# A change to a kernel

A Trainium2 kernel in raw Bass. Each change is traced through the code before it is run; then its result is given, and at the end why.

## The inputs

From the reference program:

~~~python
D_MODEL = 1024
BATCH = 1
SEQ = 256
DEPTH = 1
HEAD_DIM = 64
N_SWA_HEADS = 8
N_SWA_KV = 2
WINDOW = 128
BLOCK = 128
N_DSA_HEADS = 4
N_IDX_HEADS = 4
IDX_DIM = 64
TOPK_MAX = 256
N_MEM_HEADS = 4
MEM_LEN = 256
N_BRANCH = 3
D_FF = 4 * D_MODEL
ROPE_THETA = 10000.0
EPS = 1e-6
SWA_WIDTH = N_SWA_HEADS * HEAD_DIM
SWA_KV_WIDTH = N_SWA_KV * HEAD_DIM
DSA_WIDTH = N_DSA_HEADS * HEAD_DIM
MEM_WIDTH = N_MEM_HEADS * HEAD_DIM
IN_SPLITS = (SWA_WIDTH, SWA_KV_WIDTH, SWA_KV_WIDTH,
             DSA_WIDTH, HEAD_DIM, HEAD_DIM,
             N_IDX_HEADS * IDX_DIM, IDX_DIM, N_IDX_HEADS,
             MEM_WIDTH, N_BRANCH * D_MODEL)
D_IN = sum(IN_SPLITS)
DEPTH_2 = 2
N_A_LAYERS = DEPTH_2 // 2
N_B_LAYERS = DEPTH_2 - N_A_LAYERS
DN_ALPHA = (2.0 * DEPTH_2) ** 0.25
DN_BETA = (8.0 * DEPTH_2) ** -0.25
LN_EPS = 1e-5
FFN_DIM = int(math.ceil(8 * D_MODEL / 3 / 256)) * 256
SGU_HIDDEN = 4 * D_MODEL
SGU_HALF = SGU_HIDDEN // 2
SGU_GROUPS = 8
SGU_CHUNK = 128
N_HEADS = 16
def setup_inputs(seed=0):
    out = dict(first_inputs(seed))
    for name, value in second_inputs(seed + 1).items():
        if name != "x":
            out[name + "_2"] = value
    return out
def setup_inputs(seed=0):
    import zlib
    import numpy as np
    out = dict(_drawn_inputs(seed))
    spreads = {}
    factors = {'g_mix': 3.291,
     'b_gate': 8.0,
     'sinks': 23.624,
     'g_mem': 8.0,
     'g_mlp': 3.131,
     'g_final': 2.758,
     'rel_table_2': 4.062,
     'sgu_ln_g_2': 8.0,
     'sgu_ln_b_2': 51.02,
     'sgu_b_s_2': 4.737,
     'cmp_b1_2': 22.891}
    for name, (base, spread) in spreads.items():
        noise = np.random.default_rng([zlib.crc32(name.encode()), seed]).standard_normal(out[name].shape)
        drawn = base * np.exp(spread * noise) if base else spread * noise
        out[name] = jnp.asarray(drawn.astype(out[name].dtype))
    for name, factor in factors.items():
        out[name] = (out[name] * factor).astype(out[name].dtype)
    return out
~~~

## The kernel

This version passes the check below. Parts that the changes do not touch are left out, as marked.

~~~python
from contextlib import ExitStack
import numpy as np
import concourse.bass as bass
from concourse import mybir
F32 = mybir.dt.float32
I32 = mybir.dt.int32
BF16 = mybir.dt.bfloat16
F32R = mybir.dt.float32r
ACT = mybir.ActivationFunctionType
ALU = mybir.AluOpType
AX = mybir.AxisListType
P = 128
S = 256
NB = S // P
D = 1024
KT = D // P
HD = 64
UNIT = 2048
UC = UNIT // KT
SLOTS = 3
# ... lines 21 to 26 left out
BODY = 6
NEG = -1e30
GONE = -3e38
RMS_EPS, LN_EPS = 1e-6, 1e-5
ALPHA = (2.0 * 2) ** 0.25
# ... lines 32 to 37 stand in the diff
R_COLS = T_QM * P
MLP_CHUNKS = 4 * D // UC
FFN = 2816
FFN_CHUNKS = FFN // UC
# ... lines 42 to 52 left out
MLP_BODY, FFN_BODY = 3, 2
# ... lines 54 to 61 left out
def plan_units():
    u = [("proj", i) for i in range(N_PROJ)] + [("memkv", i) for i in range(2)]
# ... lines 64 to 95 left out
def plan_tiles():
# ... lines 97 to 99 left out
    def half_norm(n, b):
        return [("n", n, b, h) for h in range(2)]
    def shared_norm(n, units):
        (a, b) = units
        return (half_norm(n, 0) + [("n", n, 1, 0), a + (0,), b + (0,), ("n", n, 1, 1), a + (1,), b + (1,)])
    def ffn(f):
        first = [("f", f, 0, t) for t in range(2)]
        rest = [(kind, f, c, t) for c in range(1, FFN_CHUNKS) for kind in ("a1", "a3") for t in range(2)]
        if f in TOK:
            n = TOK[f]
            return (half_norm(n, 0) + [("n", n, 1, 0), first[0], ("n", n, 1, 1), first[1]] + rest[0:2] + [("ht", f)]
                    + rest[2:])
        return first + rest
    def mix(steps):
        out = []
        for s in steps:
            if s[0] == "G":
                out += [("g", 2 * s[1] + s[2])]
            elif s[0] == "T":
# ... lines 119 to 127 stand in the diff
    names += [("mw", j) for j in range(KT // 2)] + [("mg", ft) for ft in range(KT)]
    names += norm(2)
    names += [("m", 0), ("hm", 0), ("m", 1), ("rel",), ("hm", 1)]
    names += [("ma", c, f) for c in range(2, MLP_CHUNKS) for f in range(2)]
# ... lines 132 to 247 left out
TILES = plan_tiles()
# ... lines 249 to 255 left out
def rounded_rows(n, b, h):
    at = 4 * n + 2 * b + h
    return at if at else 1
# ... lines 259 to 279 left out
def two_blocks(nc, t, out):
    ctx = ExitStack()
    with ctx:
# ... lines 283 to 289 left out
        def sem(name):
            return ctx.enter_context(nc.semaphore(name))
# ... lines 292 to 296 left out
        ring = sb("ring", [P, SLOTS, UNIT])
        resid = sb("resid", [P, NB, D])
        xn = sb("xn", [P, NB, D])
        hT = sb("hT", [P, 2, KT, S], F32R)
        hT_hi, hT_lo = hT[:, 0], hT[:, 1]
# ... lines 302 to 305 left out
        with nc.sbuf_tensor("shared_rows", [P, 3 * MLP_BODY * 512], F32) as shared_rows:
# ... lines 307 to 328 left out
        stats = sb("stats", [P, NB, 4, 6])
        mv = sb("mv", [P, NB, 2])
        msq = sb("msq", [P, NB])
# ... lines 332 to 349 left out
        trig = sb("trig", [P, 2, NB, 32])
        ang = sb("ang", [P, 4, NB, 32])
# ... lines 352 to 366 left out
        memt = take(at, NB, D, of=shared_rows)
# ... lines 368 to 382 left out
        proj = take(at, NB, C_GATE)
# ... lines 384 to 430 left out
        hi_ready = sem("hi_ready")
        split_ready = sem("split_ready")
        hT_rounded = sem("hT_rounded")
# ... lines 434 to 440 stand in the diff
        mem_in, ident_in, const_in, vec_in, rel_in, sink_ld, pos_in = (
            sem(n) for n in ("mem_in", "ident_in", "const_in", "vec_in", "rel_in", "sink_ld", "pos_in"))
        fills = sem("fills")
# ... lines 444 to 450 left out
        var_ready, sd_ready, xn_ready = sem("var_ready"), sem("sd_ready"), sem("xn_ready")
        ht_rounded = sem("ht_rounded")
        angle_ready, trig_ready = sem("angle_ready"), sem("trig_ready")
# ... lines 454 to 480 left out
        def tile_ready(eng, name):
            eng.wait_ge(tile_done, TILES[name][2] + 1)
            return bank_of(name)
        def tile_copied(eng, name):
            eng.wait_ge(tile_read[TILES[name][0]], TILES[name][1] + 1)
# ... lines 486 to 499 left out
        def halves(q, n):
            place = split_slot(q)
            if place == EXTRA:
                return [r.rearrange("p k s -> p (k s)")[:, 0:n] for r in both_two]
            if place == IN_ARENA:
                return [old_rows[:, part, 0:n] for part in range(2)]
            at = split_shift(q)
            return [split[:, place, part, at:at + n] for part in range(2)]
# ... lines 508 to 565 left out
        def _(sp):
            for h in range(2):
                sp.dma_start(resid[:, 0, h * 512:(h + 1) * 512], t["x"][0, 0:P, h * 512:(h + 1) * 512]
                             ).then_inc(x_in[0][h], 16)
# ... lines 570 to 600 left out
            def load(name):
                u = UNITS[name]
                if u >= SLOTS:
                    sp.wait_ge(split_ready, AHEAD + SPLITS[ORDER[u - SLOTS]] + 1)
                if name[0] == "pdm":
                    for j, w in enumerate((t["w_proj_dsa"][0], t["w_proj_mem"][0])):
                        sp.dma_start(ring[:, u % SLOTS, j * D:(j + 1) * D].rearrange("p (k c) -> p k c", k=2),
                                     w.rearrange("(k p) c -> p k c", p=P)[:, :, name[1] * 512:(name[1] + 1) * 512]
                                     ).then_inc(arrived[u % SLOTS], 16)
                    return
                src = source(name)
                n = src.shape[1] * src.shape[2]
                dst = ring[:, u % SLOTS, 0:n].rearrange("p (k c) -> p k c", k=src.shape[1])
                sp.dma_start(dst, src).then_inc(arrived[u % SLOTS], 16)
# ... lines 615 to 617 left out
            def load_loop(first, turns, sources, between=None):
# ... lines 619 to 622 left out
                for name in ORDER[u + 1:u + BODY]:
                    load(name)
                with sp.Fori(1, turns) as i:
                    for k, src in enumerate(sources):
                        s = (u + k) % SLOTS
                        view = src(i)
                        dst = ring[:, s, :].rearrange("p (k c) -> p k c", k=view.shape[1])
                        split = sp.snap(i * BODY + (AHEAD + q + k - SLOTS + 1))
                        sp.wait_ge(split_ready, split)
                        sp.dma_start(dst, view).then_inc(arrived[s], 16)
            def column(w, c):
                return lambda i: w[:, :, bass.ds(sp.snap(i * (c[0] * UC) + c[1] * UC), UC)]
            def rows(w, c):
                return lambda i: w[bass.ds(sp.snap(i * c[0] + c[1]), 1)].rearrange("r p k c -> (r p) k c")
            def second_cmp():
                sp.wait_ge(cmp_used, 1)
                load_cmp(1, 0)
                sp.wait_ge(tile_done, TILES[("cr", 0)][2] + 1)
                load_cmp(1, 1)
            def ffn(f):
                load(("w1", f, 0))
                load(("w3", f, 0))
# ... lines 645 to 649 left out
                load(("w2", f, FFN_CHUNKS - 1))
            def some(kind, n):
                for i in range(n):
                    load((kind, i))
            def load_half(u, h):
                dst = ring[:, u, h * 4 * UC:(h + 1) * 4 * UC].rearrange("p (k c) -> p k c", k=4)
                sp.dma_start(dst, source(("proj", u))[:, 4 * h:4 * h + 4, :]).then_inc(arrived[u] if h else first_in[u], 16)
            load_half(0, 0)
            load_half(0, 1)
# ... lines 659 to 671 stand in the diff
            some("pswa", 2)
            some("pdm", 2)
            some("wout", 4)
            load(("mu", 0))
# ... lines 676 to 679 left out
            load(("md", MLP_CHUNKS - 1))
# ... lines 681 to 685 left out
            for i in KV_ORDER[0:4]:
                load(("kv", i))
# ... lines 688 to 690 left out
            for i in KV_ORDER[4:]:
                load(("kv", i))
            ffn(2)
            load(("qg", 0))
# ... lines 695 to 697 left out
            def store(b, h, q0=0, q1=2):
                cols = slice(h * 512 + q0 * 256, h * 512 + q1 * 256)
                sp.wait_ge(out_ready[b][h], q1 if (b, h) == (1, 1) else 1)
                sp.dma_start(out[0, b * P:(b + 1) * P, cols], resid[:, b, cols]).then_inc(stored, 16)
# ... lines 702 to 707 left out
        def _(pe):
# ... lines 709 to 721 left out
            def have(name):
                if name in SPLITS:
                    pe.wait_ge(split_ready, AHEAD + SPLITS[name] + 1)
# ... lines 725 to 816 left out
            def first_units(n, units, open_place, done, hidden=None, same_bank=False):
# ... lines 818 to 833 left out
                def rounded(b, h):
                    pe.wait_ge(hT_rounded, rounded_rows(n, b, h))
# ... lines 836 to 916 left out
            def proj_unit(i, b, norm=None, **extra):
                have(("proj", i))
                n = min(UC, C_GATE - i * UC)
                o = open_tile(("p", i, b))
                up_tok_split(o[:, 0:n], parts(("proj", i), KT), n, b, norm, **extra).then_inc(tile_done, 1)
                owed[0] += b
            def some_products(o, u, b, w, a, ks, start=False, stop=False):
                unit = parts(("proj", u), KT)
                for k in ks:
                    ins = mm(o[:, 0:UC], both_hT[a][:, k, b * P:(b + 1) * P], two_streams(unit[w][:, k, :]),
# ... lines 927 to 934 left out
            for h in range(2):
                turn_rows(0, 0, h)
            keep_warm(WARM_FIRST)
# ... lines 938 to 949 stand in the diff
            tile_copied(pe, ("n", 0, 0, 1))
            some_products(o, 0, 0, 0, 1, half[1])
            pe.wait_ge(first_part, 1)
            some_products(o, 0, 0, 1, 0, range(4, 6))
            have(("proj", 0))
# ... lines 955 to 962 left out
            for h in range(2):
                pe.wait_ge(hT_rounded, rounded_rows(0, 1, h))
# ... lines 965 to 972 left out
            have(("proj", 1))
            for w, a in ((0, 0), (0, 1), (1, 0)):
                ins = some_products(o1, 1, 0, w, a, half[1], stop=w == 1)
            ins.then_inc(tile_done, 1)
# ... lines 977 to 984 stand in the diff
                        settle(turn(o[:, k * N_VEC:(k + 1) * N_VEC], vec_rows[:, k * P:(k + 1) * P], N_VEC))
                    turn(o[:, V_B1:V_B1 + 4], b1_rows, 4)
                    turn(o[:, V_PE:V_PE + 32], pe_rows, 32).then_inc(tile_done, 1)
# ... lines 988 to 1004 left out
            for i in range(-(-N_TURN // 2)):
                o = open_tile(("turn", i))
                for j in range(2 * i, min(2 * i + 2, N_TURN)):
                    for b in range(NB):
                        src = roped[:, b, j * P:(j + 1) * P] if j < T_QM else \
                            proj[:, b, C_QM + (j - T_QM) * P:C_QM + (j - T_QM + 1) * P]
                        ins = turn(o[:, ((j % 2) * NB + b) * P:((j % 2) * NB + b + 1) * P], src)
# ... lines 1012 to 1024 left out
                tiles = [open_pair(("I", 2 * half + a)) for a in range(2)]
# ... lines 1026 to 1115 left out
            def split_in_turn(first, k, i, tiles):
                q = SPLITS[first] + k
                pe.wait_ge(split_ready, i * BODY + (AHEAD + q + 1))
                return [r.rearrange("p (k c) -> p k c", k=tiles) for r in halves(q + BODY, UNIT)]
            def mlp(n):
# ... lines 1121 to 1157 left out
                turns = (MLP_CHUNKS - 1) // MLP_BODY
# ... lines 1159 to 1177 left out
            def ffn(f, between=None):
# ... lines 1179 to 1244 left out
                turns = (FFN_CHUNKS - 1) // FFN_BODY
# ... lines 1246 to 1386 left out
            for b in range(NB):
                pe.wait_ge(hT_rounded, rounded_rows(7, b, 0))
# ... lines 1389 to 1396 left out
            for b in range(NB):
                pe.wait_ge(hT_rounded, rounded_rows(7, b, 1))
# ... lines 1399 to 1532 left out
        def _(act):
            link = chained(act, act_step)
            act.dma_start(g_mix_rows[GAIN_ROW:GAIN_ROW + 1, :], t["g_mix"]).then_inc(g_mix_in, 16)
            def round_unit(name, i=None, offset=0):
# ... lines 1537 to 1546 left out
                act.activation(halves(q if i is None else q + BODY, n)[0], ring[:, u % SLOTS, 0:n],
                               ACT.Copy).then_inc(hi_ready, 1)
            def round_next(name, k):
                round_unit(ORDER[UNITS[name] + k])
            def deviation(n, b):
                act.wait_ge(var_ready, NB * n + b + 1)
                src = msq[:, b:b + 1] if n < 4 else mv[:, b, 1:2]
                act.activation(sd[:, b:b + 1], src, ACT.Sqrt,
                               bias=eps[:, 0:1] if n < 4 else eps[:, 1:2]).then_inc(sd_ready, 1)
            def load_table(func):
                act.activation(table[:], eps[:, 0:1], func)
            def round_turned(n, b, hs=range(2)):
                hi = two[:, 0] if n == 1 else hT_hi
                for h in hs:
                    o = tile_ready(act, ("n", n, b, h))
                    act.activation(hi[:, 4 * h:4 * h + 4, b * P:(b + 1) * P],
                                   o[:, :].rearrange("p (k s) -> p k s", k=4), ACT.Copy).then_inc(hT_rounded, 1)
            def scale_second_half(n):
                src, dst = resid[:, 0, 512:1024], (xn if n == 2 else resid)[:, 0, 512:1024]
                if n < 4:
                    act.wait_ge(rstd_ready, shared_at(n))
                    act.activation(dst, src, ACT.Copy, scale=rstd[:, 0:1]).then_inc(rows_scaled, 1)
# ... lines 1569 to 1571 left out
                link(act.activation(shift[:], minus_mean[:], ACT.Copy, scale=rstd[:, 0:1]))
                act.activation(dst, src, ACT.Identity, bias=shift[:, 0:1], scale=rstd[:, 0:1]).then_inc(rows_scaled, 1)
            def shared_norm(n, between, following, then=None):
                load_table(ACT.Sqrt)
                deviation(n, 0)
                scale_second_half(n)
                round_turned(n, 0, (0,))
                round_unit(between)
                round_turned(n, 0, (1,))
                deviation(n, 1)
                if following:
                    load_table(following)
                round_turned(n, 1, (0,))
                if then:
                    then()
                round_turned(n, 1, (1,))
            def copy_tile(name, dst, cols=S):
                o = tile_ready(act, name)
                act.activation(dst, o[:, 0:cols], ACT.Copy).then_inc(frees(name), 1)
            def copy_streams(name, dst, cols=S, scale=1.0):
                o = tile_ready(act, name)
                act.activation(in_order(dst), from_streams(o[:, 0:cols]), ACT.Copy, scale=scale).then_inc(frees(name), 1)
            act.wait_ge(fills, 1)
            load_table(ACT.Sqrt)
            deviation(0, 0)
            def round_half(u, h):
                hi, _ = halves(u, UNIT)
                cols = slice(h * 4 * UC, (h + 1) * 4 * UC)
                act.wait_ge(arrived[u] if h else first_in[u], 16)
                act.activation(hi[:, cols], ring[:, u, cols], ACT.Copy).then_inc(hi_ready if h else first_hi[u], 1)
            def copy_proj(i, b):
                n = min(UC, C_GATE - i * UC)
                copy_streams(("p", i, b), proj[:, b, i * UC:i * UC + n], n)
            def second_rows_deviation():
                act.wait_ge(x_in[1][0], 16)
# ... lines 1607 to 1614 stand in the diff
            round_turned(0, 1, (0,))
            round_half(1, 1)
            round_turned(0, 1, (1,))
            copy_proj(0, 0)
            round_unit(("proj", 2))
            copy_proj(0, 1)
# ... lines 1621 to 1639 stand in the diff
            for b in range(NB):
                copy_streams(("mv", b), vm[:, b, :])
            round_unit(("gate", 2))
            def gate(i, f):
                f += 2 * i
                o = tile_ready(act, ("g", f))
                row = (f % 8) * N_VEC + V_BG + f // 8
                act.activation(in_order(gate_tile(f)), from_streams(o[:, 0:S]), ACT.Tanh, scale=0.5,
# ... lines 1648 to 1655 left out
            def exps(n):
# ... lines 1657 to 1660 left out
                for k, tile in enumerate(attention(n)):
                    s = probs_of(n)[:, k, 0:tile[2]]
                    ins = act.activation(s, s, ACT.Exp, bias=neg_max[:, m, k:k + 1], accum_out=row_sum[:, m, k:k + 1])
                ins.then_inc(exp_ready, 1)
            def copy_probs(n):
                tiles = attention(n)
                for p in range(4):
                    o = tile_ready(act, ("T", n, p))
# ... lines 1669 to 1672 left out
                    src = o[:, :].rearrange("p (a s) -> p a s", a=2)[:, :, 0:w]
                    act.activation(dst, src, ACT.Copy).then_inc(frees(("T", n, p)), 1)
            def copy_out(n):
                act.wait_ge(pv_done, 4 * n + 4)
                dst, src = out_place(n, 0)
                act.activation(dst, src, ACT.Copy).then_inc(o_rounded, 1)
# ... lines 1679 to 1693 left out
            for ft in range(KT):
                act.wait_ge(merged_raw, ft + 1)
                act.activation(hT_hi[:, ft, :], gate_tile(ft), ACT.Copy, scale=0.5).then_inc(merged_rounded, 1)
# ... lines 1697 to 1703 left out
            def mlp():
                first = ("mu", 1)
                turns = (MLP_CHUNKS - 1) // MLP_BODY
# ... lines 1707 to 1730 left out
            def ffn(f, following, between=None):
# ... lines 1732 to 1769 left out
                turns = (FFN_CHUNKS - 1) // FFN_BODY
# ... lines 1771 to 1793 left out
            def gelu_v(i, b):
                o = tile_ready(act, ("sv", i, b))
                act.activation(in_order(vtok[:, b, i * UC:(i + 1) * UC]), from_streams(o[:, 0:S]), ACT.Gelu).then_inc(frees(("sv", i, b)), 1)
# ... lines 1797 to 1886 left out
            act.activation(in_order(nsa_gT), from_streams(o[0:3 * NH, 0:S]), ACT.Tanh, scale=0.5).then_inc(frees(("qg",)), 1)
            def queries(i):
                copy_streams(("q", i), qT[:, i, :], scale=HD ** -0.5)
            def pair_exps(i, pairs=range(4)):
                m = i % PROBS
                for p in pairs:
                    act.wait_ge(score_taken, 4 * i + p + 1)
                    for k in (2 * p, 2 * p + 1):
                        s = prob[pair_place(i)][:, k, 0:P * (p // 2 + 1)]
                        ins = act.activation(s, s, ACT.Exp, bias=neg_max[:, m, k:k + 1], scale=-1.0,
                                             accum_out=row_sum[:, m, k:k + 1])
# ... lines 1898 to 1914 left out
            def round_attended(i):
# ... lines 1916 to 1918 left out
                act.activation(hT_hi[:, i, :], o[:, 0:S], ACT.Copy).then_inc(attended_rounded, 1)
# ... lines 1920 to 1964 left out
            act.activation(r, r, ACT.Identity, bias=last_shift[:, 0:1], scale=rstd[:, 0:1]).then_inc(last_centred, 1)
            deviation(9, 1)
            act.wait_ge(out_ready[1][1], 2)
            act.dma_start(out[0, P:2 * P, 768:1024], resid[:, 1, 768:1024]).then_inc(stored, 16)
        @block.vector
        def _(dve):
            link = chained(dve, dve_step)
            dve.sem_inc(split_ready, AHEAD)
            def angles():
# ... lines 1974 to 1976 left out
                for b in range(NB):
                    ins = dve.tensor_scalar(ang[:, 0, b, :], freq, pos_f[:, b:b + 1], None, ALU.mult)
                link(ins)
                magic = 1.5 * 2.0 ** 23
                link(dve.tensor_scalar(ang[:, 1], ang[:, 0], 1.0 / (2 * np.pi), magic, ALU.mult, ALU.add))
                link(dve.tensor_scalar(ang[:, 1], ang[:, 1], magic, None, ALU.subtract))
                rest = 2 * np.pi
                for k in range(4):
                    part = float(np.round(rest * 2.0 ** (5 + 8 * k)) / 2.0 ** (5 + 8 * k)) if k < 3 else float(np.float32(rest))
                    rest -= part
                    link(dve.scalar_tensor_tensor(out=ang[:, 0], in0=ang[:, 1], scalar=-part, in1=ang[:, 0],
                                                  op0=ALU.mult, op1=ALU.add))
                pi = float(np.nextafter(np.float32(np.pi), np.float32(0)))
                link(dve.tensor_scalar(ang[:, 2], ang[:, 0], pi, -pi, ALU.min, ALU.max))
                link(dve.scalar_tensor_tensor(out=ang[:, 1], in0=ang[:, 2], scalar=-1.0, in1=ang[:, 2],
                                              op0=ALU.mult, op1=ALU.max))
                dve.tensor_scalar(ang[:, 3], ang[:, 1], -1.0, float(np.pi / 2), ALU.mult, ALU.add).then_inc(angle_ready, 1)
            def low_unit(name, i=None, offset=0):
                u, q = UNITS[name] + offset, SPLITS[name] + offset
                dve.wait_ge(hi_ready, (0 if i is None else i * BODY) + (q + 1))
                if i is None and SPLIT_NAMES[q - 1] in BY_POOL:
                    dve.wait_ge(split_ready, AHEAD + q)
                n = width(name)
                hi, lo = halves(q if i is None else q + BODY, n)
                dve.tensor_tensor(lo, ring[:, u % SLOTS, 0:n], hi.bitcast(F32), ALU.subtract).then_inc(split_ready, 1)
            def low_next(name, k):
                low_unit(ORDER[UNITS[name] + k])
            def begin_low(name):
                u, q = UNITS[name], SPLITS[name]
                dve.wait_ge(hi_ready, q + 1)
                n = BEGUN_BY_DVE[name] * UC
# ... lines 2008 to 2018 stand in the diff
                                         in1=mv[:, b, 1:2], op0=ALU.mult, op1=ALU.add).then_inc(var_ready, 1)
            def scale_rows(n, b):
                dve.wait_ge(sd_ready, NB * n + b + 1)
                link(dve.reciprocal(rstd[:, b:b + 1], sd[:, b:b + 1]))
                for h in range(2):
                    cols = slice(h * 512, (h + 1) * 512)
                    if n == 0:
                        dve.wait_ge(g_mix_ready, h + 1)
                    dve.scalar_tensor_tensor(out=xn[:, b, cols], in0=(memt if n else resid)[:, b, cols],
                                             scalar=rstd[:, b:b + 1], in1=gain_bc[:, cols] if n else acc[h][:, :],
                                             op0=ALU.mult, op1=ALU.mult).then_inc(xn_ready, 1)
            def low_half(u):
                dve.wait_ge(first_hi[u], 1)
                hi, lo = (r[:, 0:4 * UC] for r in halves(u, UNIT))
                dve.tensor_tensor(lo, ring[:, u, 0:4 * UC], hi.bitcast(F32), ALU.subtract).then_inc(first_lo[u], 1)
            def add_rows(n, b, h):
# ... lines 2035 to 2038 left out
                r = resid[:, b, h * 512:(h + 1) * 512].rearrange("p (t c) -> p t c", t=2)
                link(dve.scalar_tensor_tensor(out=r, in0=r, scalar=ALPHA if n >= 4 else 1.0,
                                              in1=from_streams(acc[2 * b + h][:, :]), op0=ALU.mult, op1=ALU.add))
            def add_stats(b, h):
                link(dve.bn_stats(stats[:, b, h, :], resid[:, b, h * 512:(h + 1) * 512]))
# ... lines 2044 to 2046 left out
            def statistics(n, b):
                ins = dve.bn_aggr(mv[:, b, :], stats[:, b, 0:2, :])
                if n < 4:
                    link(ins)
                    ins = dve.scalar_tensor_tensor(out=msq[:, b:b + 1], in0=mv[:, b, 0:1], scalar=mv[:, b, 0:1],
                                                   in1=mv[:, b, 1:2], op0=ALU.mult, op1=ALU.add)
                ins.then_inc(var_ready, 1)
                if b == 0:
                    dve.wait_ge(gb_in, gain_loads(n))
            def make_rows(n, b, h):
                dst = xn if n == 2 else resid
                cols = slice(h * 512, (h + 1) * 512)
                r, d = resid[:, b, cols], dst[:, b, cols]
                if n < 4:
                    link(dve.tensor_tensor(d, r, gain_bc[:, cols], ALU.mult))
                else:
                    if h == 0:
                        dve.wait_ge(var_ready, NB * n + b + 1)
                    link(dve.scalar_tensor_tensor(out=d, in0=r, scalar=mv[:, b, 0:1], in1=gain_bc[:, cols],
                                                  op0=ALU.subtract, op1=ALU.mult))
# ... lines 2067 to 2075 left out
                    ins = dve.tensor_scalar(d, d, rstd[:, b:b + 1], None, ALU.mult)
                else:
                    ins = dve.scalar_tensor_tensor(out=d, in0=d, scalar=rstd[:, b:b + 1], in1=bias_bc[:, cols],
                                                   op0=ALU.mult, op1=ALU.add)
# ... lines 2080 to 2086 stand in the diff
                o = tile_ready(dve, name)
                place = (slice(None), slice(4 * h, 4 * h + 4), slice(b * P, (b + 1) * P))
                hi, lo = (two[:, 0], two[:, 1]) if n == 1 else (hT_hi, hT_lo)
                dve.tensor_tensor(lo[place], o[:, :].rearrange("p (k s) -> p k s", k=4),
                                  hi[place].bitcast(F32), ALU.subtract).then_inc(frees(name), 1)
            def shared_norm(n, between):
# ... lines 2093 to 2097 left out
                low_turned(n, 0, 0)
# ... lines 2099 to 2101 left out
                low_turned(n, 0, 1)
                make_rows(n, 1, 1)
                low_turned(n, 1, 0)
                if n == 2:
                    low_unit(between)
                low_turned(n, 1, 1)
                if n != 2:
                    low_unit(between)
            dve.memset(one_row[0:GAIN_ROW], 0.0).then_inc(g_mix_zeroed, 1)
            dve.memset(one_row[GAIN_ROW:GAIN_ROW + 1], 1.0).then_inc(g_mix_zeroed, 1)
# ... lines 2112 to 2122 stand in the diff
            dve.wait_ge(hi_ready, 2)
            dve.wait_ge(first_lo[1], 1)
            dve.wait_ge(split_ready, AHEAD + 1)
# ... lines 2126 to 2149 stand in the diff
            half_bias = colv[:, 0:KT * N_VEC]
            link(dve.tensor_scalar(half_bias, half_bias, 0.5, None, ALU.mult))
            dve.sem_inc(cols_ready, 1)
            low_unit(("memkv", 0))
            dve.wait_ge(trig_ready, 1)
            def rope(c0, nh, places):
                v = proj[:, :, c0:c0 + nh * HD].rearrange("p b (h e) -> p b h e", e=HD)
                x1, x2 = v[:, :, :, 0:32], v[:, :, :, 32:64]
                sin, cos = (trig[:, i].unsqueeze(2).to_broadcast([P, NB, nh, 32]) for i in range(2))
# ... lines 2159 to 2163 left out
                for half, (a, b, op) in enumerate(((0, 1, ALU.subtract), (2, 3, ALU.add))):
# ... lines 2165 to 2171 left out
            for b in range(NB):
                tile_copied(dve, ("p", (C_VS - 1) // UC, b))
            link(rope(C_QS, 10, [(0, 4, qs[:, :, :, 0, :]), (4, 4, qs[:, :, :, 1, :]), (8, 2, heads(T_KS, 2))]))
            low_unit(("memkv", 1))
            for b in range(NB):
                tile_copied(dve, ("p", (C_VD - 1) // UC, b))
# ... lines 2178 to 2180 left out
            for b in range(NB):
                tile_copied(dve, ("p", N_PROJ - 1, b))
# ... lines 2183 to 2213 left out
            def maxima(n, half):
                m = prob_place(n)
                if half == 0 and prob_held(n) is not None:
                    dve.wait_ge(tile_done, TILES[("T", prob_held(n), 3)][2] + 1)
                tiles = attention(n)
                for p in both(n, half):
# ... lines 2220 to 2222 left out
                    for a in range(2):
                        k = 2 * p + a
                        _, _, w, addend, scale, first = tiles[k][:6]
# ... lines 2226 to 2247 left out
            def low_out(n):
                dve.wait_ge(o_rounded, n + 1)
                hi, src = out_place(n, 0)
                lo, _ = out_place(n, 1)
                dve.tensor_tensor(lo, src, hi.bitcast(F32), ALU.subtract).then_inc(o_read, 1)
# ... lines 2253 to 2290 left out
            def low_merged(ft):
                dve.wait_ge(merged_rounded, ft + 1)
                dve.scalar_tensor_tensor(out=hT_lo[:, ft, :], in0=gate_tile(ft), scalar=0.5,
                                         in1=hT_hi[:, ft, :].bitcast(F32), op0=ALU.mult,
                                         op1=ALU.subtract).then_inc(merged_ready, 1)
# ... lines 2296 to 2303 left out
            for ft in range(KT):
# ... lines 2305 to 2308 left out
                dve.sem_inc(frees(("mg", ft)), 1)
# ... lines 2310 to 2321 left out
            def split_hidden(tile, at_hid):
                raw, hi, lo = (x.rearrange("p f s -> p (f s)") if len(x.shape) == 3 else x for x in at_hid)
                dve.tensor_copy(hi, raw).then_inc(hid_rounded, 1)
                dve.wait_ge(hid_rounded, tile)
                return dve.tensor_tensor(lo, raw, hi.bitcast(F32), ALU.subtract)
            def mlp():
# ... lines 2328 to 2364 left out
                def low_hidden(c):
                    o = tile_ready(dve, ("hm", c))
                    dve.wait_ge(ht_rounded, c + 1)
                    dve.tensor_tensor(hid_lo[:, c].rearrange("p f s -> p (f s)"), o[:, :],
                                      hid_hi[:, c].rearrange("p f s -> p (f s)").bitcast(F32),
                                      ALU.subtract).then_inc(frees(("hm", c)), 1)
                    tile_copied(dve, ("hm", c))
                    dve.sem_inc(hid_ready, 1)
                turns = (MLP_CHUNKS - 1) // MLP_BODY
# ... lines 2374 to 2401 left out
            def ffn(f, following):
# ... lines 2403 to 2412 left out
                def low_hidden():
                    o = tile_ready(dve, ("ht", f))
                    dve.wait_ge(ht_rounded, 2 + sorted(TOK).index(f) + 1)
                    dve.tensor_tensor(hid_lo[:, 0].rearrange("p f s -> p (f s)"), o[:, :],
                                      hid_hi[:, 0].rearrange("p f s -> p (f s)").bitcast(F32),
                                      ALU.subtract).then_inc(frees(("ht", f)), 1)
                    tile_copied(dve, ("ht", f))
                    dve.sem_inc(hid_ready, 1)
# ... lines 2421 to 2496 left out
                turns = (FFN_CHUNKS - 1) // FFN_BODY
# ... lines 2498 to 2524 left out
            def v_stats(b):
# ... lines 2526 to 2529 left out
                dve.bn_aggr(mv[:, b, :], stats[:, b, :, :]).then_inc(sgu_var, 1)
# ... lines 2531 to 2581 left out
            for s in range(2):
                tile_copied(dve, ("kT", s, 1))
                dve.wait_ge(k_swapped[s], 32)
                for g in range(NG):
                    for odd in range(2):
                        part = slice(64 * odd, 64 * odd + 64)
                        src = keys(s, g % 2 != odd)[part, g // 2, :]
# ... lines 2589 to 2611 left out
            def pair_maxima(i, b):
                m = i % PROBS
                if b == 0 and pair_held(i) is not None:
                    dve.wait_ge(tile_done, TILES[("pt", pair_held(i), 3)][2] + 1)
# ... lines 2616 to 2624 left out
            def compressed_maxima(c):
# ... lines 2626 to 2636 left out
                dve.tensor_tensor(v, v, cmax[:].unsqueeze(2).to_broadcast([P, NH, N_CMP]),
                                  ALU.subtract).then_inc(cscore_ready, 1)
# ... lines 2639 to 2663 left out
            def low_attended(i):
                dve.wait_ge(attended_rounded, i + 1)
                o = tile_ready(dve, ("ov", i))
                dve.tensor_tensor(hT_lo[:, i, :], o[:, 0:S], hT_hi[:, i, :].bitcast(F32),
                                  ALU.subtract).then_inc(frees(("ov", i)), 1)
                tile_copied(dve, ("ov", i))
                dve.sem_inc(attended_ready, 1)
# ... lines 2671 to 2697 left out
            for i in range(1, N_PAIR):
# ... lines 2699 to 2708 left out
                if i >= N_PAIR - 3:
                    if i == N_PAIR - 1:
                        dve.wait_ge(tile_done, TILES[("pt", N_PAIR - 2, 3)][2] + 1)
# ... lines 2712 to 2721 left out
            dve.bn_aggr(mv[:, 0, :], stats[:, 0, 0:2, :]).then_inc(var_ready, 1)
            dve.wait_ge(var_ready, NB * 9 + 1)
# ... lines 2724 to 2731 left out
            def scale(b, cols):
# ... lines 2733 to 2736 left out
            scale(0, slice(512, 1024)).then_inc(out_ready[0][1], 1)
            add(9, 1, 0)
            add(9, 1, 1)
            dve.bn_aggr(mv[:, 1, :], stats[:, 1, 0:2, :]).then_inc(var_ready, 1)
            dve.wait_ge(var_ready, NB * 9 + 2)
# ... lines 2742 to 2744 left out
            scale(1, slice(0, 512)).then_inc(out_ready[1][0], 1)
            centre(1, 1)
            for q in (2, 3):
                scale(1, slice(q * 256, (q + 1) * 256)).then_inc(out_ready[1][1], 1)
        @block.gpsimd
        def _(pool):
            link = chained(pool, pool_step)
            def rest_of_low(name):
                q, u = SPLITS[name], UNITS[name]
                n = BEGUN_BY_DVE[name] * UC
                hi, lo = halves(q, UNIT)
                pool.wait_ge(hi_ready, q + 1)
                pool.wait_ge(split_ready, AHEAD + q)
                pool.wait_ge(low_begun, list(BEGUN_BY_DVE).index(name) + 1)
                pool.tensor_tensor(lo[:, n:UNIT], ring[:, u % SLOTS, n:UNIT], hi[:, n:UNIT].bitcast(F32),
                                   ALU.subtract).then_inc(split_ready, 1)
            def second_half(n):
                d = (xn if n == 2 else resid)[:, 0, 512:1024]
# ... lines 2763 to 2786 left out
            def low_part(u, k0, k1):
                hi, lo = (r[:, k0 * UC:k1 * UC] for r in halves(u, UNIT))
                return pool.tensor_tensor(lo, ring[:, u, k0 * UC:k1 * UC], hi.bitcast(F32), ALU.subtract)
# ... lines 2790 to 2801 stand in the diff
            for ft in range(KT):
                pool.wait_ge(gated_parts, ft + 1)
                link(pool.tensor_tensor(gate_tile(ft), gate_tile(ft), gate_tile(8 + ft), ALU.add))
# ... lines 2805 to 2907 left out
~~~

## The check

Each version is built for the chip and then run in the instruction-level simulator with its race detector on. The run must end, and the outputs must be finite and agree with the reference within bounds. A version can fail by a data race, a semaphore race, a deadlock, NaN or inf, wrong values, a read of memory that it has not written, or a refusal by the build. The simulator fills memory that was never written with NaN and refuses most reads of bytes that still belong to an earlier tile.

## Change 1, to the kernel above

~~~diff
--- before.py
+++ after.py
@@ -32,6 +32,7 @@
 C_QS, C_KS, C_VS, C_QD, C_KD, C_VD, C_QI, C_KI, C_WI, C_QM, C_GATE = (
     0, 512, 640, 768, 1024, 1088, 1152, 1408, 1472, 1476, 1732)
 N_PROJ = -(-C_GATE // UC)
+MEM_UNIT = 5
 N_IDX = 4
 TOPK = min(256, S // 4)
 T_QS, T_KS, T_QD, T_KD, T_QI, T_KI, T_QM, N_TURN = 0, 4, 5, 7, 8, 10, 11, 13
@@ -119,9 +120,9 @@
                 out += [("T", s[1], p) for p in range(4)]
         return out
     names += half_norm(0, 0) + [("p", 0, 0)] + half_norm(0, 1) + [("p", 0, 1), ("p", 1, 0), ("p", 1, 1)]
-    names += [("p", i, b) for i in range(2, 4) for b in range(NB)]
-    names += half_norm(1, 0) + [("p", 4, 0)] + half_norm(1, 1) + [("p", 4, 1), ("vec",)]
-    names += [("p", i, b) for i in range(5, N_PROJ) for b in range(NB)]
+    names += [("p", i, b) for i in range(2, MEM_UNIT) for b in range(NB)]
+    names += half_norm(1, 0) + [("p", MEM_UNIT, 0)] + half_norm(1, 1) + [("p", MEM_UNIT, 1), ("vec",)]
+    names += [("p", i, b) for i in range(MEM_UNIT + 1, N_PROJ) for b in range(NB)]
     names += [("mk", f) for f in range(2)] + [("mv", b) for b in range(NB)]
     names += [("g", 0)] + [("turn", i) for i in range(-(-N_TURN // 2))] + [("g", 1)]
     names += mix(MIX1)
@@ -434,7 +435,7 @@
         first_in, first_hi, first_lo = ([sem(f"first_{what}{u}") for u in range(2)] for what in ("in", "hi", "lo"))
         g_mix_in, g_mix_ready, g_mem_in = sem("g_mix_in"), sem("g_mix_ready"), sem("g_mem_in")
         g_mix_zeroed, ident_made = sem("g_mix_zeroed"), sem("ident_made")
-        turned_by_dve, first_part = sem("turned_by_dve"), sem("first_part")
+        turned_by_dve, first_part, last_part = sem("turned_by_dve"), sem("first_part"), sem("last_part")
         tile_done = sem("tile_done")
         tile_read = [sem(f"tile_read{i}") for i in range(8)]
         x_in = [[sem("x_in00"), sem("x_in01")], [sem("x_in1")]]
@@ -659,13 +660,14 @@
             sp.dma_start(resid[:, 1, :], t["x"][0, P:2 * P, :]).then_inc(x_in[1][0], 16)
             load_half(1, 0)
             load_half(1, 1)
-            load(("proj", 2))
+            for i in range(2, 6):
+                load(("proj", i))
             sp.dma_start(const[:, P:N_CONST], t["consts"][:, P:N_CONST]).then_inc(const_in, 16)
             sp.dma_start(vec_rows, t["b_gate"].rearrange("a (r d) -> (a r) d", d=D)).then_inc(vec_in, 16)
             sp.dma_start(b1_rows, t["cmp_b1_2"].rearrange("s (m p) -> (s m) p", p=P)).then_inc(vec_in, 16)
             sp.dma_start(pe_rows, t["cmp_pe_2"].rearrange("s (j o) d -> (s j) (o d)", o=2)).then_inc(vec_in, 16)
             sp.dma_start(memt, t["mem"][0].rearrange("(b p) d -> p b d", p=P)).then_inc(mem_in, 16)
-            for i in range(3, N_PROJ):
+            for i in range(6, N_PROJ):
                 load(("proj", i))
             some("memkv", 2)
             some("gate", 12)
@@ -938,12 +940,12 @@
             half = (range(0, 4), range(4, 8))
             o = open_tile(("p", 0, 0))
             pe.wait_ge(first_hi[0], 1)
-            pe.wait_ge(hT_rounded, rounded_rows(0, 0, 0))
+            pe.wait_ge(turned_by_dve, 1)
             some_products(o, 0, 0, 0, 0, half[0], start=True)
             tile_copied(pe, ("n", 0, 0, 0))
             some_products(o, 0, 0, 0, 1, half[0])
             pe.wait_ge(hi_ready, 1)
-            pe.wait_ge(turned_by_dve, 1)
+            pe.wait_ge(hT_rounded, rounded_rows(0, 0, 1))
             some_products(o, 0, 0, 0, 0, half[1])
             pe.wait_ge(first_lo[0], 1)
             some_products(o, 0, 0, 1, 0, half[0])
@@ -977,8 +979,8 @@
             proj_unit(1, 1)
             for i in range(2, N_PROJ):
                 for b in range(NB):
-                    proj_unit(i, b, turns=1 if i == 4 else None, turned_rows=b)
-                if i == 4:
+                    proj_unit(i, b, turns=1 if i == MEM_UNIT else None, turned_rows=b)
+                if i == MEM_UNIT:
                     pe.wait_ge(vec_in, 16 * 3)
                     o = open_tile(("vec",))
                     for k in range(KT):
@@ -1607,8 +1609,13 @@
                 act.activation(xn[:, 1, :], resid[:, 1, :], ACT.Square, scale=1.0 / 32.0,
                                accum_out=msq[:, 1:2]).then_inc(var_ready, 1)
                 deviation(0, 1)
+            def memory_deviation(b):
+                act.wait_ge(mem_in, 16)
+                act.activation(xn[:, b, :], memt[:, b, :], ACT.Square, scale=1.0 / 32.0,
+                               accum_out=msq[:, b:b + 1]).then_inc(var_ready, 1)
+                deviation(1, b)
             round_half(0, 0)
-            round_turned(0, 0, (0,))
+            round_turned(0, 0, (1,))
             round_half(0, 1)
             second_rows_deviation()
             round_half(1, 0)
@@ -1621,19 +1628,20 @@
             copy_proj(1, 0)
             round_unit(("proj", 3))
             copy_proj(1, 1)
-            act.wait_ge(angle_ready, 1)
-            act.activation(trig[:], ang[:, 2:4], ACT.Sin).then_inc(trig_ready, 1)
             round_unit(("proj", 4))
-            deviation(1, 0)
             ahead = ORDER[5:]
             for i in range(2, N_PROJ):
                 for b in range(NB):
-                    if i == 4:
+                    if i == MEM_UNIT:
                         round_turned(1, b)
                     copy_proj(i, b)
                 round_unit(ahead.pop(0))
+                if i == 2:
+                    for b in range(NB):
+                        memory_deviation(b)
                 if i == 3:
-                    deviation(1, 1)
+                    act.wait_ge(angle_ready, 1)
+                    act.activation(trig[:], ang[:, 2:4], ACT.Sin).then_inc(trig_ready, 1)
             for f in range(2):
                 copy_streams(("mk", f), kmT[:, f, :])
             round_unit(ahead.pop(0))
@@ -2008,11 +2016,10 @@
                 hi, lo = halves(q, n)
                 dve.tensor_tensor(lo, ring[:, u % SLOTS, 0:n], hi.bitcast(F32), ALU.subtract).then_inc(low_begun, 1)
             def rows_deviation(n, b):
-                src = memt if n == 1 else resid
                 for h in range(2):
-                    if n == 0 and h < len(x_in[b]):
+                    if h < len(x_in[b]):
                         dve.wait_ge(x_in[b][h], 16)
-                    ins = dve.bn_stats(stats[:, b, h, :], src[:, b, h * 512:(h + 1) * 512])
+                    ins = dve.bn_stats(stats[:, b, h, :], resid[:, b, h * 512:(h + 1) * 512])
                 link(ins)
                 link(dve.bn_aggr(mv[:, b, :], stats[:, b, 0:2, :]))
                 dve.scalar_tensor_tensor(out=msq[:, b:b + 1], in0=mv[:, b, 0:1], scalar=mv[:, b, 0:1],
@@ -2080,7 +2087,7 @@
                 ins.then_inc(xn_ready, 1)
             def low_turned(n, b, h):
                 name = ("n", n, b, h)
-                if (n, b, h) == (0, 0, 1):
+                if (n, b, h) == (0, 0, 0):
                     dve.wait_ge(turned_by_dve, 1)
                 else:
                     dve.wait_ge(hT_rounded, rounded_rows(n, b, h))
@@ -2112,11 +2119,14 @@
             dve.memset(g_mix_rows[0:GAIN_ROW], 0.0).then_inc(g_mix_zeroed, 1)
             rows_deviation(0, 0)
             scale_rows(0, 0)
-            o = tile_ready(dve, ("n", 0, 0, 1))
-            dve.tensor_copy(hT_hi[:, 4:8, 0:P], o[:, :].rearrange("p (k s) -> p k s", k=4)).then_inc(turned_by_dve, 1)
+            o = tile_ready(dve, ("n", 0, 0, 0))
+            dve.tensor_copy(hT_hi[:, 0:4, 0:P], o[:, :].rearrange("p (k s) -> p k s", k=4)).then_inc(turned_by_dve, 1)
             low_turned(0, 0, 0)
             low_half(0)
             low_turned(0, 0, 1)
+            dve.wait_ge(hi_ready, 1)
+            hi, lo = (r[:, 6 * UC:UNIT] for r in halves(0, UNIT))
+            dve.tensor_tensor(lo, ring[:, 0, 6 * UC:UNIT], hi.bitcast(F32), ALU.subtract).then_inc(last_part, 1)
             scale_rows(0, 1)
             for h in range(2):
                 low_turned(0, 1, h)
@@ -2126,24 +2136,18 @@
             hi, lo = (r[:, 4 * UC:UNIT] for r in halves(1, UNIT))
             dve.tensor_tensor(lo, ring[:, 1, 4 * UC:UNIT], hi.bitcast(F32), ALU.subtract).then_inc(split_ready, 1)
             low_unit(("proj", 2))
+            low_unit(("proj", 3))
+            low_unit(("proj", 4))
             angles()
-            low_unit(("proj", 3))
+            low_unit(("proj", 5))
             dve.wait_ge(mem_in, 16)
-            rows_deviation(1, 0)
-            low_unit(("proj", 4))
             dve.wait_ge(g_mem_in, 16)
-            for bb in range(NB):
+            for b in range(NB):
+                scale_rows(1, b)
+            low_unit(("proj", 6))
+            for b in range(NB):
                 for h in range(2):
-                    dve.wait_ge(tile_done, TILES[("n", 0, bb, h)][2] + 1)
-            scale_rows(1, 0)
-            rows_deviation(1, 1)
-            low_unit(("proj", 5))
-            scale_rows(1, 1)
-            for h in range(2):
-                low_turned(1, 0, h)
-            low_unit(("proj", 6))
-            for h in range(2):
-                low_turned(1, 1, h)
+                    low_turned(1, b, h)
             o = tile_ready(dve, ("vec",))
             dve.tensor_copy(colv[:], o[:, 0:N_COLV]).then_inc(frees(("vec",)), 1)
             tile_copied(dve, ("vec",))
@@ -2790,12 +2794,14 @@
             pool.wait_ge(hi_ready, 1)
             low_part(0, 4, 6).then_inc(first_part, 1)
             pool.wait_ge(first_lo[0], 1)
-            low_part(0, 6, 8).then_inc(split_ready, 1)
+            pool.wait_ge(last_part, 1)
+            pool.sem_inc(split_ready, 1)
             pool.wait_ge(first_hi[1], 1)
             low_part(1, 0, 4).then_inc(first_lo[1], 1)
             pool.dma_start(pos_i[:], t["positions"].rearrange("a (b p) -> p (a b)", p=P),
                            allow_slow_non_contiguous=True).then_inc(pos_in, 16)
             pool.dma_start(sinks[:], t["sinks"].partition_broadcast(P)).then_inc(sink_ld, 16)
+            pool.wait_ge(hi_ready, 4)
             pool.dma_start(gain_bc, t["g_mem"][0].partition_broadcast(P)).then_inc(g_mem_in, 16)
             pool.wait_ge(tile_done, TILES[("T", 3, 3)][2] + 1)
             load_rows(2)
~~~

### Trace

1. The hunks in order.
 - `MEM_UNIT = 5`. In `plan_tiles`, the n=1 transposes and the `vec` tile move from projection unit 4 to unit 5.
 - A new semaphore, `last_part`.
 - SP: proj 2..5 are loaded ahead of consts, vec, b1, pe and mem; proj 6 follows them.
 - PE: the first tile's two waits (`turned_by_dve`, `hT_rounded`) trade places; the `turns` test moves to `MEM_UNIT`.
 - ACT: rounds half 1 of rows 0 instead of half 0; gains `memory_deviation`, which writes `xn`, `msq`, `sd`; `Sin` moves to after unit 3.
 - DVE: `rows_deviation` loses its memory branch; `low_turned` and the `tensor_copy` swap halves; a new subtraction of columns `6*UC:UNIT` of proj 0 increments `last_part`; low units, `angles` and `scale_rows(1, b)` are reordered; the `tile_done` waits for n=0 go away.
 - Pool: `low_part(0, 6, 8)` is replaced by `wait_ge(last_part, 1)` and `sem_inc(split_ready, 1)`; the `g_mem` load waits for `hi_ready` 4.

2. Tile order. `N_PROJ` is ceil(1732/256) = 7. The names run p2..p4, then n(1,0), p(5,0), n(1,1), p(5,1), vec, p6. PE tests `i == MEM_UNIT` for both turns and vec, and ACT tests it for `round_turned(1, b)`. All three agree with the plan.

3. SP order: can the earlier loads block? proj 3 (u=3, slot 0) waits for the split of proj 0, proj 4 for that of proj 1, and proj 5 for that of proj 2. The printed lines of those splits need only x, the identity, the first gains and the ring. DVE now does `low_unit` 2, 3 and 4 before `angles()`, whose waits are in left-out lines; its position data comes from Pool ahead of the new `hi_ready` 4 wait, and consts are issued once proj 5 has gone. proj 6 waits for split 3, which also comes before `angles`. `mem_in` depends on SP passing proj 5, hence on split 2, and ACT first waits for it after `round_unit` of proj 5. No cycle shows.

4. Half swap. `rounded_rows(0,0,0)` gives 1 and `rounded_rows(0,0,1)` gives 1; (0,1,0) gives 2 and (0,1,1) gives 3. ACT's first `hT_rounded` increment is now for half 1, so PE's wait for 1 before `half[1]` is met by that copy. `half[0]` waits for `turned_by_dve`, set by DVE's copy into `hT_hi[:, 0:4, 0:P]`. `low_turned(0,0,0)` waits for the same semaphore, and `low_turned(0,0,1)` for `hT_rounded` 1. In each bank the second reader follows the first one's completion. The swap is consistent.

5. `memory_deviation` writes `xn[:, b, :]`. Can PE still be transposing the old rows, now that DVE's `tile_done` waits are gone? ACT gets there after `copy_proj(2, 1)`, whose `tile_ready` waits for a `tile_done` count later than every ("n",0,·,·). PE completes matmuls in program order, as the Trainium skill states on its TensorE page, so those reads are over. `scale_rows(1, b)` then waits for `sd_ready` 3 or 4, and `sd_ready` follows the Square through `var_ready` 3 or 4. DVE's write of `xn` is therefore ordered after ACT's. The increments of `var_ready` are 1 (DVE, row block 0), 2 (ACT, row block 1), 3 and 4 (ACT, memory), as `NB * n + b + 1` expects. `sd[:, 0]` was read by DVE's reciprocal long before p(2,1) could exist. The scale of 1/32, squared and summed over 1024, is the mean square. `memt` is complete at `mem_in` 16.

6. Memory rows on DVE. `scale_rows(1, 0)` and `(1, 1)` come after both `mem_in` and `g_mem_in`. Next is `low_unit(("proj", 6))`, whose `hi_ready` 7 comes from ACT at the end of i = 3, before ACT waits for any n=1 tile. Then `low_turned(1, b, h)` follows ACT's rounding. ACT's wait for `angle_ready` comes after that rounding of proj 6, and DVE reaches `angles` earlier. This closes without a loop.

7. Split of proj 0. Its low part has four pieces: 0:4 by DVE (`first_lo[0]`), 4:6 by Pool (`first_part`), 6:8 now by DVE (`last_part`), and the total is published on `split_ready`. Pool's stream is now:
 `low_part(0, 4, 6).then_inc(first_part, 1)`
 `pool.wait_ge(first_lo[0], 1)`
 `pool.wait_ge(last_part, 1)`
 `pool.sem_inc(split_ready, 1)`
Does the `sem_inc` imply that piece 4:6 has finished? Before, the increment was attached to `low_part(0, 6, 8)`, a later instruction of the same queue, so its completion on all cores stood for the earlier piece. A bare `sem_inc` is a sequencer operation. The Trainium skill's PSUM page says that sequencer-only instructions wait for earlier ones to be dispatched, not completed, and that an increment on such an instruction is no completion signal.

8. Do the two waits bring that order indirectly? `first_lo[0]` is incremented by DVE after `first_hi[0]`; it knows nothing of Pool's piece. `last_part` comes from DVE's subtraction, which waits for `hi_ready` 1 and earlier DVE work, and no DVE line there waits for `first_part`. Only PE waits for `first_part`. No PE signal lies between Pool's piece and this `sem_inc`: DVE's preceding waits are on n(0,0) tiles, which PE finishes before its `first_part` wait. So `split_ready` can reach AHEAD+1 with the Pool subtraction still running.

9. Who relies on `split_ready` at AHEAD+1? PE is safe, because it waits for `first_part` itself ahead of `have(("proj", 0))`. SP's `load(("proj", 3))` has u = 3, waits with `sp.wait_ge(split_ready, AHEAD + SPLITS[ORDER[u - SLOTS]] + 1)`, here AHEAD+1, and writes `ring[:, 0, 0:2048]`. Pool's piece reads `ring[:, 0, 4*UC:6*UC]`, columns 1024 to 1535. The earlier SP instructions are loads of x and proj 0..2, with no `first_part` wait among the printed lines. A DMA write and a Pool read of the same SBUF bytes are left unordered.

10. Is this code's own convention consistent with that reading? Elsewhere `tile_copied(dve, ("hm", c))` stands before `dve.sem_inc(hid_ready, 1)`, and `link(...)` before `dve.sem_inc(cols_ready, 1)`: each bare increment follows a wait on the engine's own completed work. The Pool increment has none for `first_part`. In time, the DVE piece also covers 512 columns and starts after other DVE work, so the values may well come out right; the missing order remains.

11. Remaining places. DVE's `wait_ge(split_ready, AHEAD + 1)` before its own increment for proj 1 keeps the increments ordered. The `g_mem` DMA after `hi_ready` 4 has no dependent before it. Slot waits in `round_unit` (lines 1537-1546) are left out; the order of units there is unchanged.

12. Weighing. The forecast is a data race on ring slot 0: Pool's subtraction of piece 4:6 against the DMA of proj 3, since Pool's bare `sem_inc(split_ready, 1)` is not tied to that subtraction. It is a missing edge on every schedule. Nothing else printed breaks. The remaining doubt is whether the detector credits the increment with Pool's queue order.

Verdict before the run: it fails with a data race (chance of passing: 24 in 100).

### Result

The version failed with a data race.

~~~text
RaceCondition: Single-core race (core 0)
WRITE(ring) without proper synchronization with prior op READ(ring) which is Pool instruction #10, but this WRITE is only synchronized with Pool instructions through #9. The current op is SDMA packets on HWDGE queue of SP (qSPDynamicHW) engines 0,1,2,3,4,5,6,7,8,9,10,11,12,13,14,15 (#8 on engine 0).
Prior Instruction I-12838 :  PL TensorTensor wait:S[hi_ready]>=1 out=[dt.float32r@split_set+3232:[[13056, 128], [1, 512]]] in=[dt.float32@ring_set+1024:[[6144, 128], [1, 512]], dt.float32@split_set+1056:[[13056, 128], [1, 512]]] op=AluOpType.subtract  update:S[first_part]++1
Current Instruction I-61 :  SP DMACopy wait:S[split_ready]>=3 out=[dt.float32@ring_set:[[6144, 128], [256, 8], [1, 256]]] in=[dt.float32@in_w_in_set+768:[[4804, 128], [614912, 8], [1, 256]]] queue=qSPDynamicHW mode=Copy oob_is_err=True cce_op=AluOpType.bypass single_packet=False ant_dge_precooked=True  update:S[arrived0]+=16
~~~

## Trying a fix

Steps 7 to 9 found this fault. The READ(ring), Pool #10, is `low_part(0, 4, 6)`, at `ring_set+1024`, updating `first_part`; the WRITE is proj 3's load on SP after `split_ready` 3, ordered only through Pool #9. The bare `pool.sem_inc(split_ready, 1)` must wait for `first_part`.

~~~diff
--- before.py
+++ after.py
@@ -2795,4 +2795,5 @@
             low_part(0, 4, 6).then_inc(first_part, 1)
             pool.wait_ge(first_lo[0], 1)
+            pool.wait_ge(first_part, 1)
             pool.wait_ge(last_part, 1)
             pool.sem_inc(split_ready, 1)
~~~

Pool now publishes the split of proj 0 only after all three pieces have signalled completion, so the load of proj 3 follows every read of slot 0. The added wait is on Pool's own earlier instruction, hence no cycle, and no count changes. The remaining risk is a second fault hidden behind the first: the left-out slot waits in `round_unit`, or memory reused by the reordered memory rows. The printed orders weigh for a pass. Chance of passing: 85 in 100.

The patched version passed the check.

The run confirms that, with Pool's own completion awaited, the race on the ring is gone and no second fault shows in the simulator; the patched version was not run on a chip. The patch cures the fault. It gives up only the early count for proj 0, which was the fault itself, and keeps every part of the change. No other printed place shows the same slip; the lines before `dve.sem_inc(frees(("mg", ft)), 1)` are left out, so that one cannot be judged here.

## Why change 1 failed

The deciding rule is in the Trainium skill's PSUM page: an operation of the sequencer alone waits for dispatch of earlier engine work, not its completion.

In the passing kernel the later Pool piece carried the increment. Each core takes its share of a later instruction only after finishing its share of the earlier one, so that completion covered both.

A chip has the same missing order and could overwrite bytes still being read.

The trace in hindsight. Steps 7 to 9 decided it, and the message settles the doubt of step 12: the detector does not credit queue order to a bare increment.

Read of the whole kernel, step 10 is false in "each bare increment follows a wait on the engine's own completed work". `dve.sem_inc(split_ready, AHEAD)` stands at the start of DVE's stream with no such wait, and needs none. Step 7 is false in "four pieces": it lists three, 0:4, 4:6 and 6:8, and these make up the whole low part of proj 0. The finding depends on neither.

Step 3 rested on left-out lines for `angles()`, and step 11 on those of `round_unit`. The patched version passes, which settles both for the simulator.

To carry over. When a change moves an increment from a compute instruction to a bare `sem_inc`, list every earlier instruction of that engine whose completion the old increment stood for, and check that for each one that a waiter on the count relies on, a wait that implies its completion (on it or on a later compute instruction of that engine, for example) or an explicit drain of that engine after it precedes the new increment, unless the waiter gets that order elsewhere, as PE does here by its own wait for `first_part`.
